# A change to a kernel

A Trainium2 kernel in Tile. Each change is traced through the code before it is run; then its result is given, and at the end why.

## The inputs

From the reference program:

~~~python
D_MODEL = 1024
BATCH = 1
SEQ = 512
DEPTH = 1
GLA_HEADS = 4
GLA_DK = 128
GLA_DV = 256
GLA_GATE_RANK = 16
GLA_GATE_NORM = 16.0
GLA_CHUNK = 64
SWA_HEADS = 16
SWA_KV_HEADS = 4
SWA_HEAD_DIM = 64
SWA_WINDOW = 128
SWA_BLOCK = 128
ROPE_THETA = 500000.0
ROPE_DIM = SWA_HEAD_DIM // 4
PEER_HEADS = 8
PEER_NKEYS = 128
PEER_EXPERTS = PEER_NKEYS * PEER_NKEYS
PEER_QDIM = 256
PEER_TOPK = 16
PEER_TOKEN_BLOCK = 128
NORM_EPS = 1e-6
GLA_KW = GLA_HEADS * GLA_DK
GLA_VW = GLA_HEADS * GLA_DV
SWA_QW = SWA_HEADS * SWA_HEAD_DIM
SWA_KVW = SWA_KV_HEADS * SWA_HEAD_DIM
IN_SPLITS = (GLA_KW, GLA_KW, GLA_VW, GLA_VW, GLA_GATE_RANK, SWA_QW, SWA_KVW, SWA_KVW, D_MODEL, D_MODEL)
IN_WIDTH = sum(IN_SPLITS)
IN_SPLIT_POINTS = tuple(int(v) for v in np.cumsum(IN_SPLITS)[:-1])
N_HEADS_A = 8
HEAD_DIM_A = 64
ROPE_DIM_A = HEAD_DIM_A // 4
NOPE_DIM_A = HEAD_DIM_A - ROPE_DIM_A
KV_RANK = 128
IDX_HEADS = 8
IDX_DIM = 32
IDX_ROPE_DIM = IDX_DIM // 4
TOPK_MAX = 256
N_HEADS_B = 8
def setup_inputs(seed=0):
    out = dict(first_inputs(seed))
    for name, value in second_inputs(seed + 1).items():
        if name != "x":
            out[name + "_2"] = value
    return out
def setup_inputs(seed=0):
    import zlib
    import numpy as np
    out = dict(_drawn_inputs(seed))
    spreads = {}
    factors = {'norm_mix_g': 3.385,
     'b_gk': 3.519,
     'gla_norm_g': 6.246,
     'q_norm_g': 8.0,
     'k_norm_g': 8.0,
     'attn_sinks': 64.0,
     'norm_ffn_g': 8.0,
     'w_peer_q': 3.375,
     'peer_sub_keys': 3.372,
     'peer_u': 3.667,
     'peer_v': 3.343,
     'g_mix_2': 3.458,
     'g_kv_2': 28.946,
     'g_out_a_2': 64.0,
     'g_out_b_2': 64.0,
     'g_ffn_2': 37.198}
    for name, (base, spread) in spreads.items():
        noise = np.random.default_rng([zlib.crc32(name.encode()), seed]).standard_normal(out[name].shape)
        drawn = base * np.exp(spread * noise) if base else spread * noise
        out[name] = jnp.asarray(drawn.astype(out[name].dtype))
    for name, factor in factors.items():
        out[name] = (out[name] * factor).astype(out[name].dtype)
    return out
~~~

## The kernel

This version passes the check below. Parts that the changes do not touch are left out, as marked.

~~~python
from contextlib import ExitStack
import numpy as np
import concourse.bass as bass
import concourse.tile as tile
from concourse import mybir
F32 = mybir.dt.float32
F32R = mybir.dt.float32r
F16 = mybir.dt.float16
I32 = mybir.dt.int32
U32 = mybir.dt.uint32
AF = mybir.ActivationFunctionType
ALU = mybir.AluOpType
# ... lines 13 to 15 left out
P = 128
T = 512
# ... lines 18 to 22 left out
TD = T - 32 * NSET
# ... lines 24 to 34 left out
        self.at, self.n, self.parts = {}, 0, []
# ... lines 36 to 38 left out
        self.at[name] = (self.n, a.shape[1])
# ... lines 40 to 60 left out
def layout(inp):
# ... lines 62 to 66 left out
    sp = np.cumsum([0, 512, 512, 1024, 1024, 16, 1024, 256, 256, 1024, 1024])
    s = {n: w[:, sp[i]:sp[i + 1]] for i, n in enumerate(
# ... lines 69 to 107 left out
    sp = np.cumsum([0, 512, 128, 16, 256, 32, 8, 512, 512, 512, 8])
    s = {n: w[:, sp[i]:sp[i + 1]] for i, n in enumerate(
# ... lines 110 to 112 left out
    pack = _zpad(np.concatenate([w[:, sp[1]:sp[6]], s["fb"]], 1), 512)
# ... lines 114 to 127 left out
    a["keys2"] = k2
    a["pu2"] = np.ascontiguousarray(f["peer_u_2"][0].reshape(P, P, KT, P).transpose(1, 3, 2, 0).reshape(P, P, 1024))
    a["pn2"] = f["peer_u_2"][0]
    a["pm2"] = f["peer_v_2"][0]
    a["pv2"] = _vunits(f["peer_v_2"][0])
    c2.add("b_ada", _col(f["b_ada_2"][0]))
    c2.add("g_mix", _col(f["g_mix_2"][0]))
    c2.add("g_ffn", _col(f["g_ffn_2"][0]))
    c2.add("g_final", _col(f["g_final_2"]))
    c2.add("g_out", np.concatenate([_col(f["g_out_a_2"][0]), _col(f["g_out_b_2"][0])], 1))
    a["g_kv"] = np.ascontiguousarray(np.broadcast_to(f["g_kv_2"], (P, P)))
    c2.add("b_forget", f["b_forget_2"])
    fr = [(500000.0 ** (-np.arange(0, n, 2, dtype=np.float32) / np.float32(n))).astype(np.float32) for n in (16, 8)]
    c2.add("freq", np.concatenate(fr)[None])
    k = np.arange(T)[None, :]
    a["causal"] = np.where(k <= 384 + i[:, None], 0.0, NEG).astype(np.float32)
    a["consts2"] = c2.array()
    c.at.update({"2" + n: v for n, v in c2.at.items()})
    return a, c.at
class Kern:
    def __init__(self, ctx, tc, ins, cat, outs, upto, dbg):
        self.ctx, self.tc, self.nc = ctx, tc, tc.nc
        self.ins, self.cat, self.outs, self.upto, self.dbg = ins, cat, outs, upto, dbg
        self.alt, self.alt2 = 0, 0
# ... lines 152 to 158 stand in the diff
    def wsplit(self, src, raw_p, hi_p, lo_p, lo_eng=None):
        nc = self.nc
        raw = raw_p.tile([P, 1024], F32, tag="wraw", name="wraw")
        nc.sync.dma_start(raw, src)
        hi = hi_p.tile([P, 1024], F32R, tag="whi", name="whi")
        nc.scalar.copy(hi, raw)
        lo = lo_p.tile([P, 1024], F32R, tag="wlo", name="wlo")
        if lo_eng is None:
            self.alt ^= 1
            lo_eng = nc.vector if self.alt else nc.gpsimd
        lo_eng.tensor_sub(lo, raw, hi.bitcast(F32))
        return hi, lo
    def stream(self, srcs):
        self.srcs, self.raws, self.units, self.bg = list(srcs), [], [], []
    def load(self):
        if self.srcs:
            raw = self.wr.tile([P, 1024], F32, tag="wraw", name="wraw")
            self.nc.sync.dma_start(raw, self.srcs.pop(0))
            self.raws.append(raw)
    def halve(self, lo_eng=None):
        if not self.raws:
            return
        raw = self.raws.pop(0)
        hi = self.wh.tile([P, 1024], F32R, tag="whi", name="whi")
# ... lines 183 to 187 left out
        else:
            if lo_eng is None:
# ... lines 190 to 195 left out
    def unit(self, lo_eng=None, ahead=True):
        if not self.units:
            self.halve(lo_eng)
        w = self.units.pop(0)
        if ahead and not self.units:
            self.halve(lo_eng)
        return w
    def back(self, n=1):
        for _ in range(n):
            while self.bg:
                try:
                    next(self.bg[0])
                    break
                except StopIteration:
                    self.bg.pop(0)
    def streamM(self, x, pss, done, n=512, lo_eng=None, each=None, first=0):
        for u in range(first, 4):
            hi, lo = self.unit(lo_eng)
            for i in range(4):
# ... lines 215 to 222 left out
                if each is not None:
                    each(u, i)
    def streamT(self, x, lo_eng=None):
        ps = self.pa()
        self.mmU(self.unit(lo_eng), x, ps)
        return ps
# ... lines 229 to 243 left out
    def projM(self, srcs, x, pss, n=512, mid=None, pre=None):
        for u in range(4):
            if u == 3 and mid is not None:
                mid()
            hi, lo = pre.pop(0) if pre else self.wsplit(srcs[u], self.wr, self.wh, self.wl)
# ... lines 249 to 264 left out
    def square(self, x, k, eng=None, s=slice(0, T), new=None):
# ... lines 266 to 275 left out
        else:
            q = (sq(k % 2) if new is None else new())[:, :s.stop - s.start]
            nc.scalar.activation(q, x[:, k, s], AF.Square)
            (eng or nc.gpsimd).tensor_add(self.ssq[:, s], self.ssq[:, s], q)
    def rms(self, tiles=range(4)):
# ... lines 281 to 294 left out
    def bcast(self, r, tiles=range(4)):
# ... lines 296 to 299 left out
    def boundary(self, made, norm, used, nk=KT):
        halves = range(0, 2), range(2, 4)
        def go(g, n=99):
            for _ in range(n):
                if next(g, self) is self:
                    break
        go(made(0))
        m = made(1)
# ... lines 308 to 325 left out
        for _ in range(KT):
# ... lines 327 to 331 left out
    def run(self):
# ... lines 333 to 342 left out
        mk = lambda name, bufs: ctx.enter_context(tc.tile_pool(name=name, bufs=bufs, reuse_waits="tile"))
        xp, self.nrm = mk("xT", 1), mk("nrm", 1)
# ... lines 345 to 358 left out
        with ExitStack() as es:
# ... lines 360 to 367 left out
            def finish(made):
                self.boundary(made, (gs[:, 0:8], sh1), self.first_halves(), 4)
# ... lines 370 to 390 left out
    def final(self, made):
        g = self.c("2g_final")
        def norm(rb, half):
            s = HALF[half]
# ... lines 395 to 400 left out
        for _ in made(0):
            pass
        m = made(1)
        next(m)
        r = self.rms(range(0, 2))
        next(m)
        next(m)
        n = norm(self.bcast(r, range(0, 2)), 0)
        next(n)
        for _ in m:
            pass
        self.rms(range(2, 4))
        for _ in n:
            pass
        for _ in norm(self.bcast(r, range(2, 4)), 1):
            pass
    def tmp(self):
        self.alt2 ^= 1
        return self.nrm.tile([P, T], F32, tag=f"sq{self.alt2}", name="tmp")
# ... lines 420 to 423 left out
    def norm_steps(self, g, shift, rb, half=None):
        V, S = self.nc.vector, self.nc.scalar
        s = slice(0, T) if half is None else HALF[half]
        t = None if half is None else self.nrm.tile([P, T], F32, tag=f"sq{half}", name="hb")
        hs = {}
        def scaled(k):
            hs[k] = self.nrm.tile([P, T], F32, tag=f"sq{k % 2}", name="h") if half is None else t[:, HALF[k % 2]]
            V.scalar_tensor_tensor(hs[k], self.xT[:, k, s], g[:, k:k + 1], rb[:, s], op0=ALU.mult, op1=ALU.mult)
        scaled(0)
        for k in range(KT):
            hi, lo = [x[:, k, s] for x in self.h]
            pool = half is not None and k in POOLK
            add = shift is not None
# ... lines 437 to 445 left out
            if add:
                V.scalar_tensor_tensor(lo, hs.pop(k), shift[:, k:k + 1], hi.bitcast(F32), op0=ALU.add,
                                       op1=ALU.subtract)
            else:
                (self.nc.gpsimd if pool else V).tensor_sub(lo, hs.pop(k), hi.bitcast(F32))
            yield
    def out_halves(self, ws, x, add, new):
        def made(half):
            s = HALF[half]
            for n in (6, 7):
# ... lines 456 to 462 left out
                if half:
# ... lines 464 to 470 left out
        return made
    def query_halves(self):
        self.pq = [self.pa(), self.pa()]
        ws = []
        def used(half):
            s = HALF[half]
            for n in range(2):
                if not half:
                    ws.append(self.units.pop(0))
                for k in range(KT):
# ... lines 481 to 483 left out
                    if (half, n, k) == (0, 0, 3):
                        self.halve("both")
                    yield
                if half:
# ... lines 488 to 491 left out
    def attn1(self):
        nc, tc, ins = self.nc, self.tc, self.ins
        V, S, G, PE = nc.vector, nc.scalar, nc.gpsimd, nc.tensor
# ... lines 495 to 502 left out
        with ExitStack() as es, tc.manual_schedule():
            mk = lambda name, bufs: es.enter_context(tc.tile_pool(name=name, bufs=bufs, reuse_waits="tile"))
# ... lines 505 to 509 left out
            gates = []
            def gate(pg, tag="ma"):
                th = self.tmp()
                S.activation(th, pg, AF.Tanh, scale=0.5)
                sg = two.tile([P, T], F32, tag=tag, name="sg")
                V.scalar_tensor_tensor(sg, th, 1.0, pg, op0=ALU.add, op1=ALU.mult)
                return sg
            with ExitStack() as e2:
                mk2 = lambda name, bufs: e2.enter_context(tc.tile_pool(name=name, bufs=bufs, reuse_waits="tile"))
# ... lines 519 to 528 left out
                with ExitStack() as e3:
                    mk3 = lambda name, bufs: e3.enter_context(tc.tile_pool(name=name, bufs=bufs, reuse_waits="tile"))
                    last = self.gla(h, gv, o_sb, mk3, s1, kx, qx, qT, kT, lambda: gates.append(gate(self.streamT(h, V))))
                self.swa(kx, qx, qT, kT, swabias, mk2, h, lambda *a: gates.append(gate(*a)), last,
                         lambda: gates.append(self.streamT(h, V)))
            big2 = mk("abig2", 1)
            big3 = mk("abig3", 1)
            oa = [big2.tile([P, KT, T], F32R, name=n) for n in ("oah", "oal")]
            ob = [big3.tile([P, KT, T], F32R, name=n) for n in ("obh", "obl")]
            mg = [big3.tile([P, KT, T], F32R, name=n) for n in ("mgh", "mgl")]
            gh = big2.tile([P, 2], F32, name="gh")
            V.tensor_scalar(gh, self.c("g_gla"), 0.5, None, op0=ALU.mult)
            for n in range(8):
                hd, e = n // 2, n % 2
                pt = self.pb()
                for i in range(4):
                    self.transpose(pt[:, i * P:(i + 1) * P], o_sb[:, hd, i, e * P:(e + 1) * P])
                sg = gates.pop(0) if n < 3 else gate(gates.pop(0))
                if n in (0, 2, 4, 6, 7):
                    gates.append(self.streamT(h, V))
                V.scalar_tensor_tensor(sg, pt, gh[:, e:e + 1], sg, op0=ALU.mult, op1=ALU.mult)
                self.split(sg, oa[0][:, n, :], oa[1][:, n, :], G)
                pt = self.pb()
                for i in range(4):
                    self.transpose(pt[:, i * P:(i + 1) * P], qx[:, i, n * P:(n + 1) * P])
                tt = two.tile([P, T], F32, tag="mb", name="obf")
                V.tensor_copy(tt, pt)
                self.split(tt, ob[0][:, n, :], ob[1][:, n, :], G)
                del sg, tt
            del qx
# ... lines 559 to 571 stand in the diff
                V.tensor_add(m[0], m[0], m[1])
                self.split(m[0], mg[0][:, n, :], mg[1][:, n, :])
                if n:
                    nc.sync.dma_start(xT[:, n, :], ins["xT"][:, n, :])
                    if n == 1:
                        nc.sync.dma_start(xT[:, 0, :], ins["xT"][:, 0, :])
# ... lines 578 to 592 stand in the diff
            self.boundary(made, (self.c("g_ffn"), None), self.query_halves())
    def modulation(self, t):
        nc, ins = self.nc, self.ins
        V, mod, gs = nc.vector, self.mod, self.gs
        sc1, sc2 = mod[:, 8:16], mod[:, 32:40]
        cb = t[:, 0, :]
        nc.sync.dma_start(cb, ins["cb"])
        def load(n):
            if n < 48:
                nc.sync.dma_start(t[:, 1 + n % 3, :], ins["wadaT"][n])
        for n in range(3):
            load(n)
        yield
        for hf in range(2):
            c, th = cb[:, hf * 512:hf * 512 + 512], self.tmp()
            nc.scalar.activation(th, c, AF.Tanh, scale=0.5)
            V.scalar_tensor_tensor(c, th, 1.0, c, op0=ALU.add, op1=ALU.mult)
            del th
        yield
        for n in range(48):
            w = t[:, 1 + n % 3, :]
            V.tensor_tensor_reduce(w, w, cb, 0.5, 0.0, ALU.mult, ALU.add, mod[:, n:n + 1])
            load(n + 3)
            yield
# ... lines 617 to 619 left out
    def first(self, h, gv):
        nc, tc, xT = self.nc, self.tc, self.xT
        V, S = nc.vector, nc.scalar
        g = self.c("g_mix")
        src = self.ins["xT"]
        with tc.tile_pool(name="xg", bufs=1, reuse_waits="tile") as xp:
# ... lines 626 to 633 left out
            for _ in range(5):
# ... lines 635 to 637 left out
            for k in range(KT):
                S.activation(xg[0][:, k, :], xT[:, k, :], AF.Copy, scale=g[:, k:k + 1])
# ... lines 640 to 644 left out
            def each(u, i):
                nonlocal r
                if r is None and u < 2:
                    self.square(xT, 4 * u + i, V)
                elif r is None and i == 1:
# ... lines 650 to 653 left out
            for b in range(2):
                pv = [self.pa() for _ in range(4)]
                def done(i):
                    d = gv[:, i, b * 512:(b + 1) * 512]
                    if i % 2:
                        S.activation(d, pv[i], AF.Copy, scale=r[:, i:i + 1])
# ... lines 660 to 664 left out
    def gla(self, h, gv, o_sb, mk, s1, kx, qx, qT, kT, gate):
        nc, tc, ins = self.nc, self.tc, self.ins
        V, S, G, PE = nc.vector, nc.scalar, nc.gpsimd, nc.tensor
# ... lines 668 to 676 left out
        for a in atts:
            G.memset(a, 0.0)
        w = [t.rearrange("p (k n) -> p k n", n=P) for t in self.unit(ahead=False)]
        V.tensor_copy(w[0][:, :, 16:32], w[1][:, :, 16:32].bitcast(F32))
        self.halve()
        pg = self.pa()
        for k in range(KT):
            for n in range(2):
                PE.matmul(pg[:32, :], w[0][:, k, :32], h[n][:, k, :], start=(k == n == 0), stop=(k == KT - 1 and n == 1))
        glr = one.tile([32, T], F32, name="glr")
        S.copy(glr, pg[:32, :])
        del w, pg
# ... lines 689 to 691 left out
        def gates(hd):
# ... lines 693 to 697 left out
            S.activation(bs[hd], bs[hd], AF.Exp, scale=-1.0)
            V.tensor_scalar(zs[hd], zs[hd], 0.0, None, op0=ALU.min)
        def decays(hd):
            z, b = zs[hd], bs[hd]
            S.activation(b, b, AF.Ln, bias=self.ones[:, 0:1])
            G.tensor_sub(z, z, b)
        def project(n, bg=0):
            pp = self.streamT(h, V)
            self.back(bg)
            t = two.tile([P, T], F32, tag=n, name=n)
            S.activation(t, pp, AF.Copy, scale=1.0 if n == "k" else 128.0 ** -0.5)
            return t
        def exps(hd):
# ... lines 711 to 717 left out
            S.activation(d2, d2, AF.Exp, scale=1.0 / 16)
            S.activation(qe, ke, AF.Exp, scale=1.0 / 16)
            S.activation(ke, ke, AF.Exp, scale=-1.0 / 16)
            S.activation(b, b, AF.Exp, scale=1.0 / 16)
# ... lines 722 to 741 left out
        def outputs(hd, q, att, kend):
# ... lines 743 to 751 left out
            for i in range(4):
# ... lines 753 to 760 left out
                for c in range(2):
                    n = 2 * i + c
                    nxt = update(n + 1) if n < 6 else None
                    if st is not None:
                        PE.matmul(po[c * 64:(c + 1) * 64, :256], q[:, n * 64:(n + 1) * 64], st,
                                  start=False, stop=True)
                    if n < 7:
                        ns = two.tile([P, 256], F32, tag="st", name="st")
                        if st is None:
# ... lines 770 to 782 left out
        def decay():
            for hd in range(4):
                gates(hd)
# ... lines 786 to 793 left out
        for b in range(3):
            pv = [self.pa() for _ in range(4)]
# ... lines 796 to 825 left out
    def swa_rope(self, kx, qx, one):
        nc, ins = self.nc, self.ins
        V, S, G = nc.vector, nc.scalar, nc.gpsimd
        tabs = {}
        for n in ("q", "k"):
            g = self.c("gr" + n)
            for t, (half, cs) in enumerate(((0, "cos"), (1, "sin"), (1, "cos"), (0, "sin"))):
                tt = one.tile([P, 4, 8], F32, name=f"rt{n}{t}")
                G.tensor_mul(tt, self.c(cs).rearrange("p (a b) -> p a b", b=8),
                             g[:, None, half * 8:half * 8 + 8].to_broadcast([P, 4, 8]))
                tabs[n, t] = tt
        ss = one.tile([P, 4, 20], F32, name="ss")
        def norm_rope(n, nh, i, si):
# ... lines 839 to 844 left out
            for t, src in enumerate((x1, x2, x2, x1)):
                rr = r4[:, t, :nh, :]
                G.tensor_mul(rr, src, tabs[n, t][:, i:i + 1, :].to_broadcast([P, nh, 8]))
                r.append(rr)
            G.tensor_sub(x1, r[0], r[1])
            G.tensor_add(x2, r[2], r[3])
# ... lines 851 to 869 left out
    def features(self, kx, qx, qT, kT, i):
        V, S = self.nc.vector, self.nc.scalar
# ... lines 872 to 874 left out
        for q in range(2):
# ... lines 876 to 878 left out
            S.activation(qT[:, q * 4:q * 4 + 4, ts], pt.rearrange("p (a b) -> p a b", b=P), AF.Copy,
                         scale=self.c("gcq"))
# ... lines 881 to 884 left out
    def swa(self, kx, qx, qT, kT, swabias, mk, h, gate, first, later):
        nc, tc, ins = self.nc, self.tc, self.ins
        V, S, G, PE = nc.vector, nc.scalar, nc.gpsimd, nc.tensor
# ... lines 888 to 892 left out
        def scores(i, g):
# ... lines 894 to 898 left out
            pss = [self.pa() for _ in range(2)]
# ... lines 900 to 920 left out
        def flip(i, g, pr, den, mx):
# ... lines 922 to 924 left out
            for b in range(2 if i else 1):
# ... lines 926 to 928 left out
                tt = two.tile([P, 4, P], F32, tag=f"pT{b}", name="pT")
                if b:
                    put.append((tt.rearrange("p a b -> p (a b)"), pt))
                else:
                    V.tensor_copy(tt.rearrange("p a b -> p (a b)"), pt)
                pT.append(tt)
# ... lines 935 to 946 left out
        for n in range(18):
            i, g = n // 4, n % 4
            nxt = (i, g) + scores(i, g) if n < 16 else None
            if n == 0:
                pg = self.streamT(h, V)
            if n == 16:
                later()
            if nxt is not None:
                nxt = (i, g) + exps(*nxt)
            c = a[:2] + flip(*a) if a is not None else None
            while put:
                S.copy(*put.pop(0))
            if n == 0:
                self.features(kx, qx, qT, kT, 2)
                gate(pg)
                del pg
            elif n == 1:
                first()
                gate(self.streamT(h, V), "mb")
            elif n == 4:
                self.features(kx, qx, qT, kT, 3)
            if b is not None:
# ... lines 969 to 972 left out
        V = self.nc.vector
        for s, w, v, x in lists:
            V.max(v[:, 0:8], s)
        for s, w, v, x in lists:
            V.max_index(x[:, 0:8], v[:, 0:8], s)
        for s, w, v, x in lists:
            V.match_replace(w, v[:, 0:8], s, -3.0e38)
        for s, w, v, x in lists:
            V.max(v[:, 8:16], w)
        for s, w, v, x in lists:
            V.max_index(x[:, 8:16], v[:, 8:16], w)
    def select(self, i, sv, si, sp, sp2, out, later, force):
        nc = self.nc
        V, S, G, PE = nc.vector, nc.scalar, nc.gpsimd, nc.tensor
        yield 0
        cand = self.nrm.tile([P, 8, NCAND], F32, tag="ssq", name="cand")
        v1, v2 = sv[:, :, 0, :], sv[:, :, 1, :]
        runs = [(0, 1), (1, 1), (2, 1), (3, 1), (4, 1), (5, 3), (8, 8)]
        for a, m in runs:
            n = CAND[a]
            o = cand[:, :, OFF[a]:OFF[a] + m * n].rearrange("p h (a b) -> p h a b", b=n)
            V.tensor_tensor(o, v1[:, :, a:a + m, None].to_broadcast([P, 8, m, n]),
                            v2[:, :, None, 0:n].to_broadcast([P, 8, m, n]), op=ALU.add)
# ... lines 996 to 1004 stand in the diff
        V.tensor_tensor(gate, best, best[:, :, 0:1].to_broadcast([P, 8, 16]), op=ALU.subtract)
        sm = sp.tile([P, 8], F32, tag="sm", name="sm")
        yield 0.2
        def exps():
            S.activation(gate, gate, AF.Exp)
            S.activation(sm[:, 0:1], self.ones[:, 0:1], AF.Gelu)
        exp = later(exps, None)
        p16 = sp.tile([P, 8, 16], F16, tag="p16", name="p16")
        V.tensor_copy(p16, pos)
        ix = sp.tile([P, 8, 2, 16], F16, tag="ix", name="ix")
        V.tensor_copy(ix, si)
        dl = sp.tile([P, 8, 16], F16, tag="dl", name="dl")
        V.tensor_copy(dl[:, :, 0:1], ix[:, :, 0, 0:1])
        V.tensor_tensor(dl[:, :, 1:16], ix[:, :, 0, 1:16], ix[:, :, 0, 0:15], op=ALU.subtract)
        B4 = [P, 8, 16, 16]
        t1 = sp.tile([P, 16, 16, 16], F16, tag="t1", name="t1")
# ... lines 1021 to 1029 stand in the diff
        i1 = sp.tile([P, 8, 16], F32, tag="i1", name="i1")
        i2 = sp.tile([P, 8, 16], F32, tag="i2", name="i2")
        jr = sp.tile([P, 8, 16], F16, tag="jr", name="jr")
        V.tensor_add(i1, t1[:, 0:8, 0, :], t1[:, 0:8, 1, :])
        V.tensor_add(jr, t1[:, 8:16, 0, :], t1[:, 8:16, 1, :])
# ... lines 1035 to 1045 stand in the diff
        V.tensor_tensor(gate, gate, sm[:, :, None].to_broadcast([P, 8, 16]), op=ALU.mult)
        yield 0.8
        if i == 3 and NSET:
            e = sp.tile([P, 8, 16], F32, tag="e", name="e")
            V.scalar_tensor_tensor(e, i1, 128.0, i2, op0=ALU.mult, op1=ALU.add)
            V.tensor_copy(both[:, 1, :].bitcast(I32), e.rearrange("p a b -> p (a b)"))
            def move(n, kq):
                r = slice(P - 32 * (NSET - n), P - 32 * (NSET - n) + 32)
                ks = slice(kq * 32, kq * 32 + 32)
                nc.sync.dma_start(self.gset[n][ks, :, :], both[r, :, ks])
            self.moves = [lambda n=n, kq=kq: move(n, kq) for n in range(NSET) for kq in range(4)]
        def turn():
            pt = self.pb()
            for n, src in enumerate((i1, i2, gate)):
                self.transpose(pt[:, n * P:(n + 1) * P], src.rearrange("p a b -> p (a b)"))
            s = slice(i * P, (i + 1) * P)
            i1T, i2T, ghi, glo = out
            S.copy(i1T[:, s], pt[:, 0:P])
            S.copy(i2T[:, s], pt[:, P:2 * P])
            S.activation(ghi[:, s], pt[:, 2 * P:3 * P], AF.Copy, scale=32768.0)
# ... lines 1066 to 1072 stand in the diff
        i1T, i2T, ghi, glo = [t[:, t0:t0 + 16].rearrange("p (q f) -> p q f", f=2)[:, :, None, :] for t in sel]
        o1 = sp.tile(B4, F16, tag="o1", name="o1")
# ... lines 1075 to 1096 stand in the diff
        steps, starts = [], []
        for n in range(NSET):
            t0 = TD + 32 * n
            st = {}
            def start(k, what, n=n, t0=t0, st=st):
                if k == 0 and what == 0:
                    st["ht"] = gw.tile([P, D], F32, tag="ht", name="ht")
                    st["hd"] = gw.tile([P, 32], F32, tag="hd", name="hd")
                if what == 0:
                    hr = st["hr"] = gw.tile([P, 4, 32], F32, tag=f"hr{k % 2}", name="hr")
                    hs = [h[j][:, k, None, t0:t0 + 32].bitcast(F32).to_broadcast([P, 4, 32]) for j in range(2)]
                    (V if n else G).tensor_tensor(hr, hs[0], hs[1], op=ALU.add)
                else:
                    def turn(hr=st.pop("hr"), ht=st["ht"]):
                        pt = self.bank()
                        self.transpose(pt[:, :P], hr.rearrange("p a b -> p (a b)"))
                        S.copy(ht[:, k * P:(k + 1) * P], pt[:, :P])
                    self.soon(turn)
            starts.append(start)
            def issue(tab, j, n=n, st=st):
                u = gb.tile([P, D], F32, tag="gr", name="gr")
                G.indirect_dma_start(out=u, out_offset=None, in_=tab,
                                     in_offset=bass.IndirectOffsetOnAxis(ap=self.gset[n][:, 1, j:j + 1].bitcast(I32), axis=0))
                st["u", tab is vn, j] = u
            def ustep(j, n=n, st=st):
                if j == 0:
                    self.flush_later()
                u = st.pop(("u", False, j))
# ... lines 1125 to 1128 left out
            def vstep(j, n=n, t0=t0, st=st):
                v = st.pop(("u", True, j))
# ... lines 1131 to 1138 left out
                if j == 31:
                    def fin():
# ... lines 1141 to 1144 left out
                        upd_t(self.xT[:, :, t0:t0 + 32], po[:, :KT * 32].rearrange("p (a b) -> p a b", b=32))
# ... lines 1146 to 1149 left out
    def peer(self, h, nq, scores, keys_src, pu, un, pv, vn, upd, upd_t, nm, finish, side=None):
        nc, tc = self.nc, self.tc
        V, S, G, PE = nc.vector, nc.scalar, nc.gpsimd, nc.tensor
        NA = len(self.ahead)
# ... lines 1154 to 1157 left out
        with ExitStack() as es:
            mk = lambda name, bufs, e=es: e.enter_context(tc.tile_pool(name=name + nm, bufs=bufs, reuse_waits="tile"))
# ... lines 1160 to 1163 left out
                self.gset = [gw.tile([P, 2, 32], F32, name=f"gset{n}") for n in range(NSET)]
                steps, prep = self.gather_steps(h, un, vn, gw, gb, upd_t)
            with ExitStack() as e2, tc.manual_schedule():
                uahead = self.choose(h, hd, nq, scores, keys_src, pu, hscr, gscr, steps, prep, gelp, lambda n, b: mk(n, b, e2))
            vr, vh, vl, wp, gp, hp = [mk(n, b) for n, b in (("vr", 3), ("vh", 8), ("vl", 8), ("ww", 8), ("gg", 2),
                                                                ("hb", 4))]
            with tc.manual_schedule():
                self.main_loop(hd, pu, pv, upd, steps, side, finish, gscr, hscr, uahead, (gelp, vr, vh, vl, wp, gp, hp))
    def choose(self, h, hd, nq, scores, keys_src, pu, hscr, gscr, steps, prep, gelp, mk2):
        nc = self.nc
        V, S, G, PE = nc.vector, nc.scalar, nc.gpsimd, nc.tensor
        NA = len(self.ahead)
        cst = mk2("selc", 1)
        self.bank, self.soon, self.flush_later = self.pb, lambda f: f(), lambda: None
        self.offM = cst.tile([P, 16, 16], F16, name="offM")
        self.offD = cst.tile([P, 16, 16], F16, name="offD")
        self.iotaJ = cst.tile([P, 16, 16], F16, name="iotaJ")
        self.iotaM = cst.tile([P, P, 2], F16, name="iotaM")
        sel = [cst.tile([P, T], F16, name=n) for n in ("i1T", "i2T", "ghi", "glo")]
        sv = [cst.tile([P, 8, 2, 16], F32, name=f"sv{i}") for i in range(4)]
        si = [cst.tile([P, 8, 2, 16], U32, name=f"si{i}") for i in range(4)]
        sp, sp2, stp = mk2("sel1", 1), mk2("sel2", 2), mk2("stg", 2)
        keys = stp.tile(keys_src.shape, F32, tag="stage", name="keys")
# ... lines 1187 to 1196 stand in the diff
            S.activation(gel, ph[:, :TD], AF.Gelu)
            nc.sync.dma_start(hscr[ahead // 4, :, ahead % 4, :], gel)
            for f in self.moves[:2]:
# ... lines 1200 to 1206 stand in the diff
        def force(w):
            while w in waiting:
                fill(waiting[0][0])
                flush(True)
        def flush(now=False):
            nonlocal tp
            while waiting and (now or waiting[0][0] <= tp):
                t, f, cost = waiting.pop(0)
                f()
                tp = max(t, tp) + (cost or 0.0)
                now = False
        def fill(t):
            while tp < t and ahead < NA - self.ua_end:
                uahead()
                flush()
        per = nq // 4
        def best(j, qall, keys):
            nonlocal tp, tv
            for i in range(4):
                ps = self.pb()
                scores(j, [qall[:, n, :] for n in range(per)], i, ps, keys)
                w = self.nrm.tile([P, 4, P], F32, tag=f"sq{i % 2}", name="sw")
                hp = [(2 * j + m // 2, m % 2) for m in range(4)]
                self.topk16(*[(ps[:, m * P:(m + 1) * P], w[:, m, :], sv[i][:, hh, p, :], si[i][:, hh, p, :])
                              for m, (hh, p) in enumerate(hp)])
                del w
                tp += 0.9
                tv = max(tv, tp) + 4.1
        qall = None
        for j in range(4):
            for n in range(per):
                for f in prep[0:1]:
                    f()
                pq = self.pq.pop(0) if self.pq else self.streamT(h, G)
                tp += 5.2
                for f in prep[1:2]:
                    f()
                prep = prep[2:]
                if n == 0:
# ... lines 1246 to 1259 stand in the diff
            V.tensor_copy(t, self.c(n)[:, :, None].to_broadcast([P, 16, 16]))
        V.tensor_copy(self.iotaM, self.c("iota128")[:, :, None].to_broadcast([P, P, 2]))
        turns = {}
        def pick(i):
            for cost in self.select(i, sv[i], si[i], sp, sp2, sel, later, force):
                if isinstance(cost, tuple):
                    turns[i] = cost
                else:
                    yield cost
            if i == 0:
                for f in self.moves:
                    f()
                self.moves = []
                self.n_issued = min(3, len(steps))
                for st in steps[:3]:
                    st[0]()
        def maps(i):
            force(turns.pop(i))
            old = []
            for g in range(4 * i, min(4 * i + 4, NTG)):
                stage = stp.tile([P, P, 32], F32, tag="stage", name="stage")
# ... lines 1281 to 1288 stand in the diff
                            nc.sync.dma_start(gscr[:, :, g, :, :].rearrange("g p i t -> p g i t"),
                                              stage.rearrange("p (g i) t -> p g i t", i=4))
                    old.append(later(dense, 1.9))
                    del oh, dense
                del stage
        for f, i in ((pick, 3), (pick, 0), (maps, 3), (pick, 1), (maps, 0), (pick, 2), (maps, 1), (maps, 2)):
# ... lines 1295 to 1301 stand in the diff
            force(waiting[0])
        while ahead < NA - self.ua_last:
            uahead()
        return uahead
    def main_loop(self, h, pu, pv, upd, steps, start_next, finish, gscr, hscr, uahead, pools):
        nc = self.nc
        V, S, G, PE = nc.vector, nc.scalar, nc.gpsimd, nc.tensor
        ahead, late = self.ahead, self.late
        NA = len(ahead)
        NC = 128
        gelp, vr, vh, vl, wp, gp, hp = pools
        uraw, uhi, us, vraw, vs, gts, hbs, ws = {}, {}, {}, {}, {}, {}, {}, {}
        res = {}
        ubank, obank = [self.pb(), self.pb()], [self.pb(), self.pb()]
        def turn(banks):
            banks.append(banks.pop(0))
            return banks[-1]
        def products(d, g, po, t, first, last, **kw):
            for c in range(4):
                sl = slice(d % 4 * P, (d % 4 + 1) * P)
                hi, lo = vs[g, d // 4, c]
                self.mm3(po[:, t], (hi[:, sl], lo[:, sl]), [w[:, t] for w in ws[g * 4 + c]], first and c == 0,
                         last and c == 3, **kw)
# ... lines 1325 to 1332 left out
        def low_u(c):
            if c in late[1:]:
                hi, raw = uhi.pop(c), uraw.pop(c)
# ... lines 1336 to 1349 left out
        def low_v(u):
            if 0 <= u < NC:
                raw = vraw.pop(u)
# ... lines 1353 to 1357 left out
        def load_g(c):
# ... lines 1359 to 1362 left out
            if c in ahead:
                t, n = hp.tile([P, TD], F32, tag="hb", name="hb"), ahead.index(c)
# ... lines 1365 to 1367 left out
        def flush_later():
            while later:
                later.pop(0)()
        self.bank, self.soon, self.flush_later = lambda: turn(ubank), later.append, flush_later
        weights, sums = [], []
        def weigh():
            while weights:
                c, gel, wh = weights.pop()
# ... lines 1376 to 1378 left out
        def add():
            while sums:
                d, po = sums.pop()
                upd(d, po[:, :TD])
        cost = [0.65 if s in ahead else 2 for s in range(NC)]
        nst, acc, quota = len(steps), 0, []
        for s in range(NC):
            acc += cost[s]
            quota.append(min(nst, acc * nst // (sum(cost) - 16)))
        ni, nd = self.n_issued, 0
        def gathered(n):
            nonlocal nd
# ... lines 1391 to 1396 left out
        for s in range(NC + 4):
# ... lines 1398 to 1410 left out
            if s in late:
                ph = turn(ubank)
                self.mmU(us.pop(s), h, ph[:, :TD])
# ... lines 1414 to 1416 left out
            elif s in ahead:
                gel = hbs.pop(s)
            if s < self.ua_last:
                uahead(V)
                if s == self.ua_last - 1:
                    us[late[0]] = self.units.pop(0)
                    uraw.update({c: self.raws.pop(0) for c in late[1:3]})
# ... lines 1424 to 1433 left out
            if s == NC and start_next is not None:
                start_next()
            gv = s // 4 - 1
            if 0 <= gv and s < NC + 2:
                for d in PAIRS[s % 4]:
# ... lines 1439 to 1443 left out
                    if s >= NC:
                        upd(d, po[:, :TD])
                        self.square(self.xT, d)
                        res.pop(d, None)
# ... lines 1448 to 1453 left out
        def made(half):
            t = HALF[0] if not half else slice(256, TD)
            for d in range(4, KT):
                keep = d in RES
                po = res[d] if keep else self.pb()
                products(d, NC // 4 - 1, po, t, not keep, True, skip_group_check=keep and half == 1)
                if half:
                    res.pop(d, None)
                upd(d, po[:, t], t)
                self.square(self.xT, d, s=HALF[half],
# ... lines 1464 to 1466 left out
        finish(made)
    def angles(self):
        nc = self.nc
        V, S = nc.vector, nc.scalar
# ... lines 1471 to 1495 left out
    def rope(self, x, half, cos, sin, pool):
        G = self.nc.gpsimd
        n = x.shape[2]
        x1, x2 = x[:, :, :, 0:half], x[:, :, :, half:2 * half]
        r = []
        r4 = pool.tile([P, 4, 4, 8, 8], F32, tag="pr", name="rr")
        for t, (src, cs) in enumerate(((x1, cos), (x2, sin), (x2, cos), (x1, sin))):
            rr = r4[:, t, :, :n, :half]
            G.tensor_mul(rr, src, cs[:, :, None, :].to_broadcast([P, 4, n, half]))
            r.append(rr)
        G.tensor_sub(x1, r[0], r[1])
        G.tensor_add(x2, r[2], r[3])
    def attn2_start(self):
# ... lines 1509 to 1512 left out
        for _ in range(3):
# ... lines 1514 to 1516 left out
    def first_outputs(self, x):
# ... lines 1518 to 1521 left out
        for half, ks in ((1, range(KT)), (0, range(4, KT))):
            for n in range(2):
                ps, w = self.parts[n]
                for k in ks:
                    c, s = slice(k * P, (k + 1) * P), HALF[half]
                    self.mm3(ps[:, s], (w[0][:, c], w[1][:, c]), (x[0][:, k, s], x[1][:, k, s]), k == ks[0],
                             half == 1 and k == KT - 1)
# ... lines 1529 to 1531 left out
    def finish_output(self, x):
        ps, w = self.parts.pop(0)
# ... lines 1534 to 1540 left out
    def first_halves(self):
        self.pq = [self.pa() for _ in range(4)]
        n = FIRST
        def used(half):
            for u in range(2):
                hi, lo = self.units[u]
                for kk in range(2):
                    k = 2 * u + kk
                    s = slice(kk * 512, kk * 512 + n)
                    for i in range(2 * half, 2 * half + 2):
# ... lines 1551 to 1553 left out
                if half:
# ... lines 1555 to 1558 left out
            if half:
                self.units = self.units[2:]
        return used
    def attn2(self, gate, gs2, sh2):
        nc, tc, ins = self.nc, self.tc, self.ins
        V, S, G, PE = nc.vector, nc.scalar, nc.gpsimd, nc.tensor
        xT = self.xT
        with ExitStack() as es, tc.manual_schedule():
            mk = lambda name, bufs: es.enter_context(tc.tile_pool(name=name, bufs=bufs, reuse_waits="tile"))
# ... lines 1568 to 1583 left out
            def project(dst, w, tick, first=0):
                pv = self.pq if first else [self.pa() for _ in range(4)]
# ... lines 1586 to 1605 left out
            def latents():
# ... lines 1607 to 1612 left out
                G.memset(krd, 0.0)
# ... lines 1614 to 1616 left out
                S.activation(iw, iw, AF.Exp, scale=-1.0)
# ... lines 1618 to 1635 left out
            def index():
                yield from latents()
# ... lines 1638 to 1647 left out
                for i in (3, 2, 1):
                    nk = (i + 1) * P
                    t = iqd.pop(i)
# ... lines 1651 to 1662 left out
                    for hd in range(8):
# ... lines 1664 to 1666 left out
                        S.activation(rl[:, :nk], ps[:, :nk], AF.Relu, scale=32.0 ** -0.5)
# ... lines 1668 to 1673 left out
                yield from best(3)
# ... lines 1675 to 1714 left out
            for j in range(4):
                for dst in (qbT, kbT):
                    pp = self.streamT(h, G)
# ... lines 1718 to 1731 left out
            def halves(i):
# ... lines 1733 to 1736 left out
                G.memset(t[:, :, 3, :], 0.0)
                V.tensor_sub(t[:, :, 1, :], q, t[:, :, 0, :])
                dq[i] = t
            def queries(i):
                qrd = dq.pop(i)
# ... lines 1742 to 1790 left out
            def flip(kind, i, q, pr, den):
                V.reciprocal(den, den)
                pts = []
                for b in range(i + 1):
# ... lines 1795 to 1797 left out
                    tt = ptp.tile([P, 4, P], F32, tag="pT", name="pT")
                    if b % 2:
                        put.append((tt.rearrange("p a b -> p (a b)"), pt))
                    else:
                        V.tensor_copy(tt.rearrange("p a b -> p (a b)"), pt)
                    pts.append(tt)
# ... lines 1804 to 1851 left out
            prep = [[] for _ in order]
            for n, (kind, i, q) in enumerate(order):
                if kind and not q:
                    for f, m in ((halves, 4), (queries, 2), (latent_queries, 1)):
                        if n > 3 or f is not halves:
# ... lines 1857 to 1860 left out
            def filler(n, m):
                for _ in range(sched.get(n - len(order), (0, 0, 0))[m]):
                    next(fill, None)
            halves(3)
            for n in range(len(order) + 3):
# ... lines 1866 to 1872 left out
                if c is not None:
# ... lines 1874 to 1877 left out
                if b is not None:
                    r = outputs(*b)
                    if r is not None:
# ... lines 1881 to 1885 left out
                if nxt is not None:
                    nxt = u + exps(*nxt)
                if a is not None:
                    b = a[:3] + flip(*a)
                filler(n, 2)
                while put:
                    S.copy(*put.pop(0))
                a = nxt
                next(slow, None)
                posts = [g for g in posts if next(g, True) is None]
            del nxt, a, b, c
            while posts:
                posts = [g for g in posts if next(g, True) is None]
                n += 1
                filler(n, 0)
            for _ in fill:
                pass
# ... lines 1903 to 1906 left out
            for n in range(6):
                po = self.finish_output(h) if n < 2 else self.streamT(h, V)
                ws = n == 5 and [self.unit(V), self.unit(ahead=False)]
# ... lines 1910 to 1912 left out
            made = self.out_halves(ws, h, add,
                                   lambda: two.tile([P, T], F32, tag="ol", name="sq"))
            self.boundary(made, (gs2, sh2), self.query_halves())
# ... lines 1916 to 1918 left out
def kernel(**inputs):
    import concourse.bacc as bacc
    from concourse.bass_utils import run_bass_kernel_spmd
# ... lines 1922 to 1933 left out
~~~

## The check

Each version is built for the chip and then run in the instruction-level simulator with its race detector on. The run must end, and the outputs must be finite and agree with the reference within bounds. A version can fail by a data race, a semaphore race, a deadlock, NaN or inf, wrong values, a read of memory that it has not written, or a refusal by the build. The simulator fills memory that was never written with NaN and refuses most reads of bytes that still belong to an earlier tile. Tile gives a tile its slot at its first write; tiles of one tag take their slots in the order in which the code first writes them, while other ready work may be reordered; a deadlock over slots is found when the kernel is built.

## Change 1, to the kernel above

~~~diff
--- before.py
+++ after.py
@@ -152,7 +152,7 @@
         self.ahead = [c for c in range(P) if c // 4 % 2 == 0 and c < 112]
         self.late = [c for c in range(P) if c not in self.ahead]
         self.ua_last = 4
-        self.ua_end, self.behind = 6, 4
+        self.ua_end, self.behind = 6, 0.5
     def dump(self, name, t):
         if name in self.dbg:
             self.nc.sync.dma_start(self.dbg[name], t)
@@ -559,13 +559,18 @@
             ada = self.modulation(big.tile([P, 4, D], F32, tag="qx", name="ada"))
             for n in range(KT):
                 m = []
+                if n < 2:
+                    next(ada)
                 for o, nm in ((oa, "a"), (ob, "b")):
-                    for _ in range(3):
-                        next(ada, None)
-                    pg = gates.pop() if gates else self.streamT(h)
+                    pg = gates.pop() if gates else self.streamT(h, V)
+                    if n:
+                        next(ada)
                     th = self.nrm.tile([P, T], F32, tag=f"sq{len(m)}", name="th")
                     S.activation(th, pg, AF.Tanh, scale=0.5)
-                    py = self.streamT(o)
+                    py = self.streamT(o, V)
+                    if n:
+                        next(ada)
+                        next(ada)
                     mm = two.tile([P, T], F32, tag="m" + nm, name="m")
                     V.scalar_tensor_tensor(mm, th, 1.0, py, op0=ALU.add, op1=ALU.mult)
                     m.append(mm)
@@ -578,15 +583,16 @@
             def add(n, po, s=slice(0, T)):
                 V.scalar_tensor_tensor(xT[:, n, s], po, 0.5, xT[:, n, s], op0=ALU.mult, op1=ALU.add)
             angles = self.angles()
-            for _ in ada:
-                pass
             for n in range(6):
                 po = self.streamT(mg, V)
+                next(ada)
                 ws = n == 5 and [self.unit(V), self.unit(ahead=False)]
                 add(n, po)
                 self.square(xT, n)
                 if n in (0, 1, 3):
                     next(angles)
+            for _ in ada:
+                pass
             del po
             made = self.out_halves(ws, mg, add,
                                    lambda: two.tile([P, T], F32, tag="ma", name="sq"))
@@ -996,9 +1002,10 @@
         best = sp.tile([P, 8, 16], F32, tag="best", name="best")
         pos = sp.tile([P, 8, 16], U32, tag="pos", name="pos")
         work = self.nrm.tile([P, 8, NCAND], F32, tag="sq0", name="work")
+        yield 1.6
         for hd in range(0, 8, 2):
             self.topk16(*[(cand[:, n, :], work[:, n, :], best[:, n, :], pos[:, n, :]) for n in (hd, hd + 1)])
-            yield 1.4
+            yield 1.6
         del cand, work
         both = sp.tile([P, 2, P], F32, tag="gate3" if i == 3 else "gate", name="gate")
         gate = both[:, 0, :].rearrange("p (a b) -> p a b", b=16)
@@ -1021,9 +1028,10 @@
         ge = sp.tile(B4, F16, tag="ge", name="ge")
         V.tensor_tensor(ge, p16[:, :, None, :].to_broadcast(B4), self.offM[:, None, :, :].to_broadcast(B4),
                         op=ALU.is_ge)
+        yield 2.2
         V.tensor_tensor(t1[:, 0:8], ge, dl[:, :, :, None].to_broadcast(B4), op=ALU.mult)
         V.tensor_tensor(t1[:, 8:16], ge, self.offD[:, None, :, :].to_broadcast(B4), op=ALU.mult)
-        yield 5.5
+        yield 3.4
         for w in (8, 4, 2):
             V.tensor_add(t1[:, :, 0:w, :], t1[:, :, 0:w, :], t1[:, :, w:2 * w, :])
         yield 2.4
@@ -1035,11 +1043,12 @@
         V.tensor_tensor(jr, p16, jr, op=ALU.subtract)
         V.tensor_tensor(ge, jr[:, :, None, :].to_broadcast(B4), self.iotaJ[:, None, :, :].to_broadcast(B4),
                         op=ALU.is_equal)
+        yield 2.3
         V.tensor_tensor(ge, ge, ix[:, :, 1, :, None].to_broadcast(B4), op=ALU.mult)
         for w in (8, 4, 2):
             V.tensor_add(ge[:, :, 0:w, :], ge[:, :, 0:w, :], ge[:, :, w:2 * w, :])
         V.tensor_add(i2, ge[:, :, 0, :], ge[:, :, 1, :])
-        yield 5.8
+        yield 4.0
         force(exp)
         V.tensor_reduce(sm, gate, axis=AX.X, op=ALU.add)
         V.reciprocal(sm, sm)
@@ -1066,7 +1075,7 @@
             V.scalar_tensor_tensor(glo[:, s], pt[:, 2 * P:3 * P], 32768.0, ghi[:, s], op0=ALU.mult, op1=ALU.subtract)
         if i * P < TD:
             yield later(turn, 0.6)
-    def one_hots(self, t0, sel, sp, sp2):
+    def one_hots(self, t0, sel, sp, sp2, made):
         V = self.nc.vector
         B4 = [P, 8, P, 2]
         io = self.iotaM[:, None, :, :].to_broadcast(B4)
@@ -1075,22 +1084,23 @@
         ah, al, o2 = [sp2.tile(B4, F16, tag=n, name=n) for n in ("ah", "al", "o2")]
         V.tensor_tensor(o1, io, i1T.to_broadcast(B4), op=ALU.is_equal)
         V.tensor_tensor(ah, o1, ghi.to_broadcast(B4), op=ALU.mult)
+        yield 2.4
         V.tensor_tensor(al, o1, glo.to_broadcast(B4), op=ALU.mult)
         V.tensor_tensor(o2, io, i2T.to_broadcast(B4), op=ALU.is_equal)
-        return ah, al, o2
+        yield 2.3
+        made += [ah, al, o2]
     def gate_map(self, oh, stage, half):
         S, PE = self.nc.scalar, self.nc.tensor
         ah, al, o2 = oh
         for q in range(4):
             pg = self.pb()
             for f in range(4):
-                o = pg[:, f * P:(f + 1) * P]
+                o = pg.rearrange("p (i f) -> p i f", f=4)[:, :, f]
                 n, m = 2 * q + f // 2, f % 2
                 PE.matmul(o, ah[:, n, :, m], o2[:, n, :, m], start=True, stop=False)
                 PE.matmul(o, al[:, n, :, m], o2[:, n, :, m], start=False, stop=True)
             tt = half * 16 + q * 4
-            S.activation(stage[:, :, tt:tt + 4].rearrange("p i f -> p f i"),
-                         pg.rearrange("p (f i) -> p f i", f=4), AF.Copy, scale=2.0 ** -15)
+            S.activation(stage[:, :, tt:tt + 4], pg.rearrange("p (i f) -> p i f", f=4), AF.Copy, scale=2.0 ** -15)
     def gather_steps(self, h, un, vn, gw, gb, upd_t):
         nc = self.nc
         V, S, G, PE = nc.vector, nc.scalar, nc.gpsimd, nc.tensor
@@ -1187,10 +1197,12 @@
         nc.sync.dma_start(keys, keys_src)
         self.srcs += [pu[c] for c in (self.ahead + self.late[:3])[3 if nq == 8 else 0:]]
         ahead, tv, tp, waiting, self.moves = 0, 0.0, 0.0, [], []
-        def uahead(eng=G):
-            nonlocal ahead, tp
+        def uahead(eng=V):
+            nonlocal ahead, tp, tv
             ph = self.pa()
             self.mmU(self.unit(eng), hd, ph[:, :TD])
+            if eng is V:
+                tv += 1.15
             if waiting and waiting[0][2] is None and waiting[0][0] <= tp + 4:
                 waiting.pop(0)[1]()
             gel = gelp.tile([P, TD], F32, tag="gel", name="gel")
@@ -1200,7 +1212,7 @@
                 f()
             self.moves = self.moves[2:]
             ahead += 1
-            tp += 4.6
+            tp += 4.2
         def later(f, cost=0.0):
             waiting.append((tv, f, cost))
             return waiting[-1]
@@ -1246,14 +1258,14 @@
                     if qall is not None:
                         best(j - 1, qall, keys)
                         if per == 2:
-                            uahead()
+                            uahead(G)
                     qall = None
                     qall = sp.tile([P, per, T], F32, tag="ge" if per == 2 and j % 2 else "t1", name="q")
                 S.copy(qall[:, n, :], pq)
                 del pq
         for f in prep:
             f()
-        uahead()
+        uahead(G)
         best(3, qall, keys)
         del qall, keys
         for t, n in ((self.offM, "off"), (self.offD, "offd"), (self.iotaJ, "iota16")):
@@ -1281,8 +1293,8 @@
                 for half in range(2):
                     if len(old) > 1:
                         force(old.pop(0))
-                    oh = self.one_hots(g * 32 + half * 16, sel, sp, sp2)
-                    yield 4.6
+                    oh = []
+                    yield from self.one_hots(g * 32 + half * 16, sel, sp, sp2, oh)
                     def dense(oh=oh, stage=stage, half=half, g=g):
                         self.gate_map(oh, stage, half)
                         if half:
@@ -1295,7 +1307,7 @@
             if f is maps and i * P >= TD:
                 continue
             for cost in f(i):
-                tv += cost * 1.1
+                tv += cost * 1.05
                 fill(tv - self.behind)
                 flush()
         while waiting:
~~~

### Trace

1. The diff, hunk by hunk.
 - `self.behind` goes from 4 to 0.5, and only paces emission.
 - attn1: the `next(ada)` calls are spread out, and `streamT` gets V for the low halves. This touches the `qx` tile, nrm tags sq0/sq1 and `mod`.
 - The `ada` drain moves behind the six-trip loop.
 - select: extra yields around `cand`/`work`, `ge`, `t1`.
 - `one_hots` becomes a generator that fills the list `made`.
 - `gate_map`: PSUM columns go from f-major to stride 4, and the evacuation pattern follows.
 - `uahead`: V by default, `tv += 1.15`, `tp += 4.2`. The early calls pass G.
 - maps uses `yield from`; the cost factor is 1.05.

2. Count of `ada`. `modulation` yields 1 + 1 + 48 = 50 times. The new calls: n=0 makes 1, n=1 makes 1 + 2·3 = 7, and n=2..7 make 6 each, so 36. That is 44, and six more in the output loop give 50. A bare `next(ada)` would raise on call 51. Call 50 stops at the last yield, and `for _ in ada` then runs the tail. The tail lines are left out, but they still run before `boundary`, which uses `self.c("g_ffn")`.

3. Does the deferred second step collide with `th`? At n=1 `modulation` calls `self.tmp()` twice, so it takes sq0 and sq1, one buffer each, while the Python name `th` still names the n=0 sq1 tile. The last reader of that tile is `V.scalar_tensor_tensor(mm, th, 1.0, py, ...)` at n=0, already issued. Does the bound name hold the slot? The n=7 `th` also stays bound while `norm_steps` takes `tag=f"sq{half}"` for half 1 in the same attn1 call. A release therefore follows the accessors, and the slot is free.

4. Ring in `t`: `w = t[:, 1 + n % 3, :]` is reduced, then `load(n + 3)` overwrites the same plane (n=0 and 3 share plane 1, n=44 and 47 plane 3). Tile orders the DMA behind the reduce. Loads on the sync queue wait only for earlier work, so no circle forms. `mod` columns are each written once by the reduces, 0 to 47.

5. select. `yield 1.6` falls after `cand` is written and before `work` is. Closures that can run there (`turn`, `dense`, `uahead`) use, among others, `pb`/`pa` banks, stage, gel and weight tiles. None writes sq0 or ssq. The yields after `ge` leave `ge`, `t1`, `dl`, `jr`, `ix` untouched, since picks run one after another. `force(exp)` still precedes the `tensor_reduce` over `gate`.

6. gate_map. With f=4, output column `i*4 + f` takes f = 0..3, so 4·128 = 512 fp32 fill one bank. Does `start=True` of f=1 spoil f=0? The Trainium skill's PSUM page says the first matmul clears bits over the whole bank and leaves data alone, and that a strided output sets bits only on its own columns. Group f=0 is finished by its al matmul before f=1 starts, so its sum stands. Within f, the second matmul finds its columns set and adds. Evacuation: `stage[:, :, tt:tt + 4]` is [P,128,4] and the source `(i f)` is [P,128,4], with i and f matched. The old form wrote the same (i, tt+f) elements. Output is fp32 at 4-byte steps, which is legal.

7. one_hots. `made += [ah, al, o2]` runs after the last yield and before `yield from` returns, so `dense(oh=oh)` gets a filled list. `ah, al, o2 = oh` unpacks three. `nonlocal ahead, tp, tv` names variables set in `choose`.

8. Pacing. Does `fill` run out? NA is 14 groups of 4 = 56, so `fill` stops at 50. After `best(3)`, tv − tp is 13.7 (nq 8: 86.5 against 72.8), with 4 uaheads used. Each V uahead gains 4.2 − 1.15 = 3.05. With NSET 4 (that line is left out; a smaller NSET adds work), the end of the second full maps costs 1.05·(4·23.3 + 16·4.7) = 176.8, less about 30 from closures, plus 13.7. That needs roughly 52 uaheads, and 46 remain (49 when per is 4). So `fill` runs dry during maps(1), and tp then moves only through `force`.

9. Consequence for sel2, two slots each for ah, al and o2. While dry, `force(old.pop(0))` emits dense h−2 before half h, and h−1 stays waiting. maps(1) ends with dense 6 and 7 unemitted. maps(2) has a fresh `old = []`, so half 0 writes a third `ah` with both slots still to be read. Is this a deadlock? V stops at that write until PE has run dense 6. Dense 6 is emitted at half 2, when `force` takes 6, 7, 8 in order. On PE nothing stands before it that needs V past the blocked write: `fill` adds no uahead (the 50 is reached for good), `turn(2)` is already out, and dense uses only PE, S and a sync DMA. PE runs 6, S evacuates, the slot frees, and V proceeds; half 1 and dense 7 go likewise. The circle would need a V-fed uahead ahead of dense 6 on PE, and `ahead < NA - self.ua_end` bars it. This holds if the builder keeps order per engine; a single program-wide order would leave it stuck.

10. `i1`, `i2`, `gate` have one buffer, so can `turn(0)` still wait when pick 1 writes `i1`? At that stage `fill(tv - 0.5)` still works. One `yield 1.6` puts tp past the turn's time, so `flush` emits it before the top-k loop. For pick 2, `turn(1)` stands first in the queue, ahead of the maps(0) denses, and `flush` and the `old` forces keep it moving.

11. uahead on V: `lo` is made by `tensor_sub` on V from earlier DMA and S work. wl slots free by earlier PE reads and `pa` banks by the Gelu on S, all earlier in the code. After the maps, `while waiting` empties the queue before the last uaheads run.

12. Weighing. Values, PSUM groups and generator counts close. The riskiest new access is the third `ah` write at the start of maps(2), closed by the absence of V-fed PE work once `ahead < NA - self.ua_end` is false. A build-time slot deadlock there is the first fault to expect if that ordering is stricter. The forecast is a pass.

Verdict before the run: it passes the check (chance of passing: 66 in 100).

### Result

The version passed the check. It also gave the right result on a Trainium2 chip.

## Why change 1 passed

A near version deadlocked:

~~~text
DeadlockException: Deadlock detected!
Tile tmp_3023 (needed by I-3024, InstActivation from kernel.py::609) is waiting for a slot of tag 'sq0' of pool 'nrm' (bufs=1); all of that tag's slots are held by th_2987.
If the tiles on a line above must be live at the same time, raise bufs= for their tag or give some of them another tag.
  line 1936, in kernel: with tile.TileContext(nc) as tc:
~~~

From that version to this one:

~~~diff
--- before.py
+++ after.py
@@ -560,12 +560,16 @@
             for n in range(KT):
                 m = []
+                if n < 2:
+                    next(ada)
                 for o, nm in ((oa, "a"), (ob, "b")):
                     pg = gates.pop() if gates else self.streamT(h, V)
-                    next(ada, None)
+                    if n:
+                        next(ada)
                     th = self.nrm.tile([P, T], F32, tag=f"sq{len(m)}", name="th")
                     S.activation(th, pg, AF.Tanh, scale=0.5)
                     py = self.streamT(o, V)
-                    next(ada, None)
-                    next(ada, None)
+                    if n:
+                        next(ada)
+                        next(ada)
                     mm = two.tile([P, T], F32, tag="m" + nm, name="m")
                     V.scalar_tensor_tensor(mm, th, 1.0, py, op0=ALU.add, op1=ALU.mult)
@@ -580,8 +584,7 @@
                 V.scalar_tensor_tensor(xT[:, n, s], po, 0.5, xT[:, n, s], op0=ALU.mult, op1=ALU.add)
             angles = self.angles()
-            for _ in ada:
-                pass
             for n in range(6):
                 po = self.streamT(mg, V)
+                next(ada)
                 ws = n == 5 and [self.unit(V), self.unit(ahead=False)]
                 add(n, po)
@@ -589,4 +592,6 @@
                 if n in (0, 1, 3):
                     next(angles)
+            for _ in ada:
+                pass
             del po
             made = self.out_halves(ws, mg, add,
~~~

The riskiest place is the second step of `modulation`, which takes two `self.tmp()` tiles from the single-buffer tags `sq0` and `sq1`. Those are the tags of `th` in the gate loop.

In the near version (n = 0, first inner pass), the first `next(ada, None)` runs the loads, `th` is written into `sq0`, and the next call, after `py`, runs the tanh step. `tmp_3023`, likely the tile of `nc.scalar.activation(th, c, AF.Tanh, scale=0.5)`, needs `sq0`, held by `th_2987`. That `th` is freed only by `V.scalar_tensor_tensor(mm, th, 1.0, py, ...)`, which stands behind the vector work that waits for the tmp. The message names the tag and the holder; the blocked reader follows from the code.

The passing version puts `if n < 2: next(ada)` before the inner loop. At n = 0 it runs the loads; at n = 1 it runs the tanh step, when both earlier `th` tiles have had their readers issued. Every call between a `th` write and its reader is then a reduce step, which takes no nrm tile.

The starting kernel was protected because its three `next(ada, None)` calls stood before the first `th`. The rule comes from the code and the message: with one buffer, a reader of the holder may not follow the new writer's dependants on an in-order queue.

The trace in hindsight. Step 3 decided it: it asked whether the deferred tanh step collides with `th` and closed it on the reader already issued. It argued from the `sq1` tile only and did not quote `if n < 2:`, though the near version's blocked tag was `sq0`. Recounts hold: 44 + 6 = 50 calls against 1 + 1 + 48 yields, 56 − 6 = 50, 86.5 − 72.8 = 13.7, 1.05 · 168.4 = 176.8.

Step 12 ranked the third `ah` write first; the near run failed at the nrm tags instead. Step 8 took NSET as 4, a left-out value, and step 11 leaned on left-out lines. The pass settles that no slot deadlock was found at `ah`, but not whether `fill` ran dry.

To carry over. When a generator's steps are spread through a loop, find the step that takes tiles and check that it runs where no tile of the same single-buffer tag still awaits its reader.
